# A change to a kernel

A Trainium2 kernel in raw Bass for eight cores. Each change is traced through the code before it is run; then its result is given, and at the end why.

## The inputs

From the reference program:

~~~python
D_MODEL = 1024
BATCH = 1
SEQ = 512
DEPTH = 1
MLA_HEADS = 8
MLA_NOPE = 64
MLA_ROPE = 32
MLA_V = 64
MLA_Q_RANK = 384
MLA_KV_RANK = 256
RET_HEADS = 4
RET_DK = 64
RET_DV = 128
RET_CHUNK = 128
FF_DIM = 2816
Q_BLOCK = 128
ROPE_BASE = 10000.0
NORM_EPS = 1e-6
GN_EPS = 1e-6
IN_SIZES = (MLA_Q_RANK, MLA_KV_RANK, MLA_ROPE,
            RET_HEADS * RET_DK, RET_HEADS * RET_DK, RET_HEADS * RET_DV, RET_HEADS * RET_DV,
            D_MODEL, D_MODEL)
IN_WIDTH = sum(IN_SIZES)
kernel_name = "hybrid_mla_retention_gated_macaron"
_drawn_inputs = setup_inputs
def setup_inputs(seed: int = 0) -> dict:
    key = jax.random.key(seed)
    ks = jax.random.split(key, 24)
    f32 = jnp.float32
    def w(k, shape, fan_in):
        return jax.random.normal(k, (DEPTH,) + shape, f32) * (fan_in ** -0.5)
    def gain(k, n):
        return 1.0 + 0.02 * jax.random.normal(k, (DEPTH, n), f32)
    return {
        "x": jax.random.normal(ks[0], (BATCH, SEQ, D_MODEL), f32),
        "positions": jnp.broadcast_to(jnp.arange(SEQ, dtype=jnp.int32), (BATCH, SEQ)),
        "ffn1_pre_w": gain(ks[1], D_MODEL),
        "ffn1_w1": w(ks[2], (D_MODEL, 2 * FF_DIM), D_MODEL),
        "ffn1_w2": w(ks[3], (FF_DIM, D_MODEL), FF_DIM),
        "ffn1_post_w": gain(ks[4], D_MODEL),
        "mix_pre_w": gain(ks[5], D_MODEL),
        "w_in": w(ks[6], (D_MODEL, IN_WIDTH), D_MODEL),
        "mla_q_norm_w": gain(ks[7], MLA_Q_RANK),
        "mla_w_uq": w(ks[8], (MLA_Q_RANK, MLA_HEADS * (MLA_NOPE + MLA_ROPE)), MLA_Q_RANK),
        "mla_kv_norm_w": gain(ks[9], MLA_KV_RANK),
        "mla_w_ukv": w(ks[10], (MLA_KV_RANK, MLA_HEADS * (MLA_NOPE + MLA_V)), MLA_KV_RANK),
        "ret_gn_w": gain(ks[11], RET_HEADS * RET_DV),
        "w_branch_mla": w(ks[12], (MLA_HEADS * MLA_V, D_MODEL), MLA_HEADS * MLA_V),
        "w_branch_ret": w(ks[13], (RET_HEADS * RET_DV, D_MODEL), RET_HEADS * RET_DV),
        "w_out": w(ks[14], (D_MODEL, D_MODEL), D_MODEL),
        "mix_post_w": gain(ks[15], D_MODEL),
        "ffn2_pre_w": gain(ks[16], D_MODEL),
        "ffn2_w1": w(ks[17], (D_MODEL, 2 * FF_DIM), D_MODEL),
        "ffn2_w2": w(ks[18], (FF_DIM, D_MODEL), FF_DIM),
        "ffn2_post_w": gain(ks[19], D_MODEL),
    }
def setup_inputs(seed=0):
    import zlib
    import numpy as np
    out = dict(_drawn_inputs(seed))
    spreads = {}
    factors = {'ffn1_post_w': 3.93,
     'mla_q_norm_w': 8.0,
     'mla_kv_norm_w': 8.0,
     'ret_gn_w': 32.568,
     'mix_post_w': 11.041,
     'ffn2_pre_w': 19.289,
     'ffn2_post_w': 34.744}
    for name, (base, spread) in spreads.items():
        noise = np.random.default_rng([zlib.crc32(name.encode()), seed]).standard_normal(out[name].shape)
        drawn = base * np.exp(spread * noise) if base else spread * noise
        out[name] = __import__('jax').numpy.asarray(drawn.astype(out[name].dtype))
    for name, factor in factors.items():
        out[name] = (out[name] * factor).astype(out[name].dtype)
    return out
~~~

## The kernel

This version passes the check below. Parts that the changes do not touch are left out, as marked.

~~~python
import math
import concourse.bass as bass
from concourse import mybir
F32 = mybir.dt.float32
F32R = mybir.dt.float32r
I32 = mybir.dt.int32
ACT = mybir.ActivationFunctionType
ALU = mybir.AluOpType
AX = mybir.AxisListType
CORES = 8
P = 128
D = 1024
KD = D // P
T = 512
TB = T // P
OWN = T // CORES
FF = 2816
NJ = FF // P
PART = [8, 7, 7]
PART0 = [0, 8, 15]
QR, KVR = 384, 256
NQ, NKV = QR // P, KVR // P
HEADS, NOPE, ROPE, DV = 8, 64, 32, 64
DQK = NOPE + ROPE
RH, RDK, RDV = 4, 64, 128
EPS = 1e-6
ROPE_BASE = 10000.0
MASKED = -1e30
HALF = D // 2
HP = HEADS // 2
QUARTER = HALF // 2
BY_COLUMN = [half * HP + c for c in range(HP) for half in range(2)]
UNIT = KD * P
W1_UNITS, W2_UNITS = 2 * NJ, len(PART) * KD
RING = 4
HALVES = [slice(0, T // 2), slice(T // 2, T)]
KV_UNITS = ["ckv0", "ckv1", "kr", "rk0", "rk1", "rv0", "rv1", "rv2", "rv3", "kn", "v"]
UF1 = 0
UM = UF1 + W1_UNITS + W2_UNITS
U_END = UM + len(KV_UNITS)
UNIT_OF = {name: UM + i for i, name in enumerate(KV_UNITS)}
W1_COLS = [512, 512, 384]
W1_COL0 = [0, 512, 1024]
OWN_PRODUCTS = ([("cqrq", KD, QR + RH * RDK, 2), ("rg", KD, RH * RDV, 4), ("gm", KD, D, 2), ("gr", KD, D, 2),
                 ("uq", NQ, HEADS * P, 2), ("br", 4, D, 2), ("bm", 4, D, 2), ("wo", KD, D, 2)]
                + [(f"w1_{i}", KD, 4 * w, 1) for i, w in enumerate(W1_COLS)] + [("w2", NJ, D, 2)])
OWN_UNITS = [(name, k0, min(step, rows - k0), width) for name, rows, width, step in OWN_PRODUCTS
# ... lines 48 to 51 left out
OWN_SIZE = 2048
RQ = RH * RDK
CQ0 = (QR + RQ) // 2
EARLY_SLOTS, SLOTS = 8, 15
RING_SLOTS, LATENT_SLOT, KEY_SLOTS, INPUT_SLOTS = (8, 9, 10, 11), 12, (13, 14), (15, 16)
EARLY_UNITS = [u[0] for u in OWN_UNITS].index("br")
SLOT_ORDER = [12, 6, 7, 0, 1, 9, 11, 2, 3, 4, 5, 8, 10, 13, 14]
SLOT_OF = [INPUT_SLOTS[n - OWN_UNIT0["uq"]] if u[0] == "uq" else
           n % EARLY_SLOTS if n < EARLY_UNITS else SLOT_ORDER[(n - EARLY_UNITS) % SLOTS]
           for n, u in enumerate(OWN_UNITS)]
TURN_OF = [SLOT_OF[:n + 1].count(SLOT_OF[n]) for n in range(len(OWN_UNITS))]
PRE1, POST1, PREM, CKV = 0, 1, 3, 5
SPLIT = {POST1: 1}
CHUNKS = [KD, KD, 1, KD, KD, NKV]
FIRST_HALF = (POST1, PREM)
SQ0 = [sum(CHUNKS[:n]) for n in range(len(CHUNKS) + 1)]
AS_IT_IS = (CKV,)
# ... lines 69 to 75 left out
NCOLS = _at
BY_UNIT = ["ckv0", "ckv1", "kr", "rk0", "rk1", "rvb0", "rvb1", "rvb2", "rvb3"]
PRODUCTS = [("ckv0", 0, 1), ("ckv1", 1, 1), ("kr", 2, 1), ("rk0", 3, 1), ("rown", 5, 1), ("rk1", 4, 1), ("cqrq", 5, 1),
# ... lines 79 to 86 left out
BY_MADE = [name for name, _, _ in PRODUCTS if name not in BY_UNIT]
BANK = {name: bank for name, bank, _ in PRODUCTS}
MADE = {name: i + 1 for i, name in enumerate(BY_MADE)}
READ = {name: sum(r for _, b, r in PRODUCTS[:i + 1] if b == bank) for i, (name, bank, _) in enumerate(PRODUCTS)}
READERS = {name: r for name, _, r in PRODUCTS}
RELEASE, _count = [], 0
LAST_PART = {"bm": "bm1", "wo": "wo1", "w1_0": "u0", "w1_1": "u1", "w1_2": "u2", "w2": "f"}
# ... lines 94 to 99 left out
def pi_parts(n):
    rest, out = 2 * math.pi, []
    for i in range(n):
        step = 2.0 ** (-9 - 12 * i)
        part = math.floor(rest / step) * step if i < n - 1 else rest
        out.append(part)
        rest -= part
    return out
def build(nc, x, pos, wf1, wkv, wown, cols, consts, rows, mask, decay, out):
    top = [-(-nc.sbuf_base // 128) * 128]
    def at(name, shape, dt, offset):
        return nc.alloc_sbuf_tensor_at(name, shape, dt, offset=offset)
    def place(name, shape, dt):
        size = (math.prod(shape[1:]) * 4 + 31) // 32 * 32
        top[0] += size
        return at(name, shape, dt, top[0] - size)
# ... lines 116 to 119 left out
    raw, whi, wlo = ([at(f"{n}{s}", [P, UNIT], dt, raw_at + 4 * UNIT * (RING * i + lies[s])) for s in range(RING)]
                     for i, (n, dt) in enumerate((("raw", F32), ("whi", F32R), ("wlo", F32R))))
    xh_at = top[0]
    xh = place("xh", [P, KD, T], F32R)
    xl = place("xl", [P, KD, T], F32R)
    fo = at("fo", [P, KD, T], F32, xh_at)
    sq = [place(f"sq{s}", [P, T], F32) for s in range(2)]
    av = [place(f"av{s}", [P, T], F32) for s in range(2)]
    acc_at = top[0]
    acc = place("acc", [P, T], F32)
    rsb = place("rsb", [P, T], F32)
# ... lines 131 to 146 left out
    hres = at("hres", [P, KD, T], F32, u + 90112)
# ... lines 148 to 199 left out
    psum = nc.alloc_psum_tensor("psum", [P, 8, T], F32)
    COL, BC, SECOND = 6, 7, 3
    def g(name, i=0, rows=slice(0, P)):
        return gain[rows, COLS[name] + i:COLS[name] + i + 1]
    def gains(name, n):
        return gain[:, COLS[name]:COLS[name] + n]
    sems = ("blank_ready first0 first1 first_hi first_lo raw0 raw1 raw2 raw3 cols_landed cst_landed hi_ready "
            "lo_ready unit_used x0 x1 x2 x3 x4 x5 x6 x7 xh_ready xl_ready sq_ready acc_ready col_ready "
            "rms_ready rc_ready dg_ready bc_ready rsb_ready rscol_ready gs_ready silu_ready sgr_ready a_ready "
            "ah_ready al_ready f_copied fs_ready h_ready pos_landed preloaded half_done chain act_chain "
# ... lines 210 to 214 left out
    S = {n: nc.alloc_semaphore(n) for n in sems}
    def s3(e, lhs_hi, lhs_lo, rhs_hi, rhs_lo, dst, start, stop):
        e.matmul(dst, lhs_hi, rhs_hi, start=start, stop=False, skip_group_check=True)
        e.matmul(dst, lhs_hi, rhs_lo, start=False, stop=False, skip_group_check=True)
        return e.matmul(dst, lhs_lo, rhs_hi, start=False, stop=stop, skip_group_check=True)
    def bank_free(e, name):
        before = READ[name] - READERS[name]
        if before:
            e.wait_ge(S[f"bank{BANK[name]}_read"], before)
    def made(e, name):
        e.wait_ge(S["made"], MADE[name])
    def frees(ins, name):
        ins.then_inc(S[f"bank{BANK[name]}_read"], 1)
    def was_read(e, name):
        e.wait_ge(S[f"bank{BANK[name]}_read"], READ[name])
    def of(name, rows=slice(0, P), cols=slice(0, T)):
        return psum[rows, BANK[name], cols]
    A, B = slice(0, OWN), slice(OWN, P)
    def o_block(i, rows):
        return of(f"o{i}", rows, slice(0, 2 * P)).rearrange("p (c t) -> p c t", c=2)[:, :, rows]
    def load(e, src, n0):
        if n0 >= RING:
            e.wait_ge(S["lo_ready"], n0 - RING + 1)
        e.dma_start(raw[n0 % RING][:], src).then_inc(S[f"raw{n0 % RING}"], 16)
    def load_half(e, src, n0, half):
        cols = slice(UNIT // 2 * half, UNIT // 2 * (half + 1))
        e.dma_start(raw[n0][:, cols], src[:, cols]).then_inc(S[f"raw{n0}" if half else f"first{n0}"], 16)
    def split_hi_half(e, n0, half):
        cols = slice(UNIT // 2 * half, UNIT // 2 * (half + 1))
        e.wait_ge(S[f"raw{n0}" if half else f"first{n0}"], 16)
        e.activation(whi[n0][:, cols], raw[n0][:, cols], ACT.Copy).then_inc(S["hi_ready" if half else "first_hi"], 1)
    def split_lo_half(e, n0, half):
        cols = slice(UNIT // 2 * half, UNIT // 2 * (half + 1))
        e.wait_ge(S["hi_ready" if half else "first_hi"], n0 + 1)
        e.tensor_tensor(wlo[n0][:, cols], raw[n0][:, cols], whi[n0][:, cols].bitcast(F32),
                        ALU.subtract).then_inc(S["lo_ready" if half else "first_lo"], 1)
    def split_hi(e, n0):
        if n0 >= U_END:
            return
        e.wait_ge(S[f"raw{n0 % RING}"], 16 * (n0 // RING + 1))
        if n0 >= RING:
            e.wait_ge(S["unit_used"], n0 - RING + 1)
        e.activation(whi[n0 % RING][:], raw[n0 % RING][:], ACT.Copy).then_inc(S["hi_ready"], 1)
    def split_lo(e, n0):
        if n0 >= U_END:
            return
        e.wait_ge(S["hi_ready"], n0 + 1)
        e.tensor_tensor(wlo[n0 % RING][:], raw[n0 % RING][:], whi[n0 % RING][:].bitcast(F32),
                        ALU.subtract).then_inc(S["lo_ready"], 1)
    def tile(n0, k):
        return whi[n0 % RING][:, P * k:P * k + P], wlo[n0 % RING][:, P * k:P * k + P]
    def blocks_of(n):
        return (0, 1) if n in FIRST_HALF else (2, 3) if n - 1 in FIRST_HALF else range(TB)
    def tokens_of(n):
        return slice(P * blocks_of(n)[0], P * (blocks_of(n)[-1] + 1))
    BY_HALVES = (PREM, PREM + 1)
    def square_at(n, i):
        return (sq + av)[i % 4] if n in BY_HALVES else sq[(SQ0[n] + i) % 2]
    def square(e, n, i, src, cols=slice(0, T)):
        slots = 4 if n in BY_HALVES else 2
        if i >= slots:
            e.wait_ge(S["acc_ready"], AC0[n] + i - slots + 1)
        elif n:
            e.wait_ge(S["col_ready"], n - 1 if n == PREM + 1 else n)
        if i == 2 and n == PREM:
            e.wait_ge(S["al_ready"], NJ)
        e.activation(square_at(n, i)[:, cols], src, ACT.Square).then_inc(S["sq_ready"], 1)
    def accumulate(e, n, i):
        if i == CHUNKS[n] - 1 and n in AS_IT_IS:
            return
        e.wait_ge(S["sq_ready"], SQ0[n] + i + 1)
        t = slice(0, T) if n == POST1 and i < KD - SPLIT[n] else tokens_of(n)
        src = square_at(n, i)[:, t]
        if i == 0 and n - 1 != POST1:
            if n:
                e.wait_ge(S["col_ready"], n - 1 if n == PREM + 1 else n)
            e.tensor_copy(acc[:, t], src).then_inc(S["acc_ready"], 1)
        else:
            e.wait_ge(S["acc_ready"], AC0[n] + i)
            e.tensor_tensor(acc[:, t], acc[:, t], src, ALU.add).then_inc(S["acc_ready"], 1)
    def sum_columns(e, n):
        if n:
            e.wait_ge(S["rms_ready"], n)
        last_sq = square_at(n, CHUNKS[n] - 1)
        sources = [acc, last_sq] if n in AS_IT_IS else [acc]
        e.wait_ge(S["acc_ready"], AC0[n + 1])
        for b in blocks_of(n):
            for i, src in enumerate(sources):
                if src is last_sq and b == blocks_of(n)[0]:
                    e.wait_ge(S["sq_ready"], SQ0[n + 1])
                mm = e.matmul(psum[:, COL, b:b + 1], src[:, P * b:P * b + P], ones[:, 0:1],
                              start=i == 0, stop=i == len(sources) - 1)
        mm.then_inc(S["col_ready"], 1)
    def root(e, n, width, halve=False):
        e.wait_ge(S["col_ready"], n + 1)
        if n:
            e.wait_ge(S["rc_ready"], n)
        c = slice(blocks_of(n)[0], blocks_of(n)[-1] + 1)
        e.activation(rms[:, c], psum[:, COL, c], ACT.Sqrt, bias=g("eps4" if halve else "eps"),
                     scale=(4.0 if halve else 1.0) / width).then_inc(S["rms_ready"], 1)
    def invert(e, n):
        e.wait_ge(S["rms_ready"], n + 1)
        if n:
            e.wait_ge(S["dg_ready"], n)
        c = slice(blocks_of(n)[0], blocks_of(n)[-1] + 1)
        e.reciprocal(rcol[:, c], rms[:, c]).then_inc(S["rc_ready"], 1)
        e.wait_ge(S["rc_ready"], n + 1)
        if n:
            e.wait_ge(S["bc_ready"], n)
        shape = [P, c.stop - c.start, P]
        e.tensor_tensor(dg[:, c, :], ident[:, None, :].broadcast_to(shape), rcol[:, c, None].broadcast_to(shape),
                        ALU.mult).then_inc(S["dg_ready"], 1)
    def broadcast(e, n):
        e.wait_ge(S["dg_ready"], n + 1)
        if n == PREM:
            e.wait_ge(S["fs_ready"], KD)
        elif n in (POST1, PREM + 1, CKV):
            e.wait_ge(S["rsb_ready"], {POST1: 1, PREM + 1: 2, CKV: 3}[n])
        b = SECOND if n == POST1 + 1 else BC
        t = tokens_of(n)
        e.matmul(psum[:, b, t], ones, dg[:].rearrange("p b t -> p (b t)")[:, t], start=True,
                 stop=True).then_inc(S["bc_ready"], 1)
    preloads = [0]
    def preload(e, func):
        if preloads[0]:
            e.wait_ge(S["preloaded"], preloads[0])
        e.activation(unread[:], g("eps"), func).then_inc(S["preloaded"], 1)
        preloads[0] += 1
    def keep_rs(e, n):
        e.wait_ge(S["bc_ready"], n + 1)
        if n == PREM:
            e.wait_ge(S["al_ready"], NJ)
        t = tokens_of(n)
        e.activation(rsb[:, t], psum[:, BC, t], ACT.Copy).then_inc(S["rsb_ready"], 1)
    PRE = ("pre1", "prem")
    def entered(s, half, k):
        return k + 1 if s == 0 else KD + KD * half + k + 1
    def enter_act(e, s, k, half=0):
        t = HALVES[half] if s else slice(0, T)
        if s == 0:
            if k == 0:
                e.wait_ge(S["cols_landed"], 16)
            e.wait_ge(S[f"x{k}"], 16)
        else:
            e.wait_ge(S["h_ready"], KD * half + k + 1)
        e.activation(xh[:, k, t], hres[:, k, t], ACT.Copy, scale=g(PRE[s], k)).then_inc(S["xh_ready"], 1)
        if s and half:
            square(e, PREM + 1, k, hres[:, k, t], t)
    def enter_dve(e, s, k, half=0):
        t = HALVES[half] if s else slice(0, T)
        e.wait_ge(S["xh_ready"], entered(s, half, k))
        e.scalar_tensor_tensor(out=xl[:, k, t], in0=hres[:, k, t], scalar=g(PRE[s], k),
                               in1=xh[:, k, t].bitcast(F32), op0=ALU.mult, op1=ALU.subtract).then_inc(S["xl_ready"], 1)
    def last_out(e, half):
        t = HALVES[half]
        src = psum[:, 5 - half, t]
        square(e, POST1 + half, KD - 1 if half == 0 else 0, src, t)
        e.activation(fo[:, KD - 1, t], src, ACT.Copy, scale=g("post1", KD - 1)).then_inc(S["f_copied"], 1)
    SPLIT_AT = (1, 5)
    SUM_AT, CAST_AT = (1, 3), (4, 6)
    LAG = 2
    WARM_START = 28
    block = nc.Block()
    with block as block:
        @block.sync
        def _(sp):
            load_half(sp, wf1[0], 0, 0)
            sp.dma_start(gain[:], cols).then_inc(S["cols_landed"], 16)
            for k in range(KD):
                sp.dma_start(hres[:, k, :], x[:, k, :]).then_inc(S[f"x{k}"], 16)
                if k == 0:
                    load_half(sp, wf1[1], 1, 0)
                if k == KD // 2 - 1:
                    for n in range(2):
                        load_half(sp, wf1[n], n, 1)
            load(sp, wf1[2], 2)
            sp.dma_start(cst[:], consts).then_inc(S["cst_landed"], 16)
            load(sp, wf1[3], 3)
            sp.dma_start(posi[:], pos).then_inc(S["pos_landed"], 16)
            for n in range(RING, UM):
                load(sp, wf1[n], n)
            for n in range(UM, UM + RING):
                load(sp, wkv[n - UM], n)
            def own(n):
                name, _, rows_in, width = OWN_UNITS[n]
                slot = SLOT_OF[n]
                if TURN_OF[n] > 1:
                    done, value = RELEASE[max(m for m in range(n) if SLOT_OF[m] == slot)]
                    sp.wait_ge(S[done], value)
                elif slot < EARLY_SLOTS:
                    sp.wait_ge(S["unit_used"], UM - 2 + (slot >= 2) + (slot >= 3))
                elif slot in INPUT_SLOTS:
                    sp.wait_ge(S["unit_used"], UNIT_OF["rv1"] + 1)
                elif slot in KEY_SLOTS:
                    made(sp, "s3")
                elif slot == LATENT_SLOT:
                    sp.wait_ge(S["cnl_ready"], NKV)
                    sp.wait_ge(S["rqT_ready"], 2)
                elif slot in RING_SLOTS[::2]:
                    made(sp, "v3")
                else:
                    sp.wait_ge(S["unit_used"], UNIT_OF["rv3"] + 1)
                size = rows_in * width
                sp.dma_start(wring[slot][:, 0:size], wown[n][:, 0:size]).then_inc(S[f"own{slot}"], 16)
            before = {UM + RING: 4, UM + RING + 3: EARLY_SLOTS - 4}
            early = iter(range(EARLY_SLOTS))
            for n in range(UM + RING, U_END):
                for _ in range(before.get(n, 0)):
                    own(next(early))
                load(sp, wkv[n - UM], n)
            sp.dma_start(maskb[:], mask).then_inc(S["mask_landed"], 16)
            sp.wait_ge(S["sin_ready"], 4)
            sp.dma_start(dec[:], decay).then_inc(S["dec_landed"], 16)
            sp.dma_start(postm_row[:], rows[:, 0, :]).then_inc(S["postm_landed"], 16)
            for n in range(EARLY_SLOTS, len(OWN_UNITS)):
                own(n)
                if n == EARLY_UNITS:
                    sp.dma_start(post2_row[:], rows[:, 1, :]).then_inc(S["post2_landed"], 16)
            for i in range(2):
                part = slice(QUARTER * i, QUARTER * (i + 1))
                sp.wait_ge(S["fin_ready"], i + 1)
                sp.dma_start(out[:, part], fin[:, part]).then_inc(S["out_landed"], 16)
            sp.wait_ge(S["out_landed"], 2 * 16)
        @block.tensor
        def _(pe):
            def first_units(s, n0, banks):
                for half in range(2 if s else 1):
                    t = HALVES[half] if s else slice(0, T)
                    lags = [LAG if s and half == 0 and c == 2 else 0 for c in range(len(banks))]
                    for step in range(KD + max(lags)):
                        if step < KD:
                            pe.wait_ge(S["xl_ready"], entered(s, half, step))
                        for c, dst in enumerate(banks):
                            k = step - lags[c]
                            if not 0 <= k < KD:
                                continue
                            if s == 0 and k == 0:
                                pe.wait_ge(S["first_lo"], n0 + c + 1)
                            if k == (0 if s else KD // 2) and half == 0:
                                pe.wait_ge(S["lo_ready"], n0 + c + 1)
                            hi, lo = tile(n0 + c, k)
                            mm = s3(pe, hi, lo, xh[:, k, t], xl[:, k, t], psum[:, dst, t], k == 0, k == KD - 1)
                            if k == KD - 1 and (half or not s):
                                mm.then_inc(S["unit_used"], 1)
                        if s and step == SUM_AT[half]:
                            sum_columns(pe, (POST1 + 1, PREM)[half])
                        if s and step == CAST_AT[half]:
                            broadcast(pe, (POST1 + 1, PREM)[half])
            def unit8(n0, dst, ks=range(KD)):
                if ks[0] == 0:
                    pe.wait_ge(S["lo_ready"], n0 + 1)
                for k in ks:
                    hi, lo = tile(n0, k)
                    mm = s3(pe, hi, lo, xh[:, k, :], xl[:, k, :], dst, k == 0, k == KD - 1)
                if ks[-1] == KD - 1:
                    mm.then_inc(S["unit_used"], 1)
            pe.wait_ge(S["blank_ready"], 1)
            for _ in range(WARM_START):
                pe.matmul(psum[:, BC, 0:P], rsb[:, 0:P], rsb[:, 0:P], start=True, stop=True)
            first_units(0, 0, (0, 2))
            unit8(2, psum[:, 1, :])
            unit8(3, psum[:, 3, :], range(1))
            pe.wait_ge(S["cst_landed"], 16)
            sum_columns(pe, PRE1)
            unit8(3, psum[:, 3, :], range(1, 3))
            broadcast(pe, PRE1)
            unit8(3, psum[:, 3, :], range(3, KD))
            for j in range(2, NJ):
                for up, done in enumerate(("gs_ready", "a_ready")):
                    pe.wait_ge(S[done], j - 1)
                    unit8(2 * j + up, psum[:, j % 2 + 2 * up, :])
            nb = W1_UNITS
            for m in range(KD - 1):
                if m >= 2:
                    pe.wait_ge(S["sq_ready"], SQ0[POST1] + m - 1)
                for part, tiles_in in enumerate(PART):
                    n0 = nb + 3 * m + part
                    pe.wait_ge(S["lo_ready"], n0 + 1)
                    if m < 2:
                        pe.wait_ge(S["al_ready"], PART0[part] + tiles_in)
                    for k in range(tiles_in):
                        j = PART0[part] + k
                        hi, lo = tile(n0, k)
                        mm = s3(pe, hi, lo, ah[:, j, :], al[:, j, :], psum[:, 4 + m % 2, :], j == 0, j == NJ - 1)
                    mm.then_inc(S["unit_used"], 1)
            n0 = nb + 3 * (KD - 1)
            tiles_of = [(n0 + part, k, k == n - 1) for part, n in enumerate(PART) for k in range(n)]
            for half in range(2):
                t = HALVES[half]
                pe.wait_ge(S["sq_ready"], SQ0[POST1] + KD - 2 + half)
                for j, (n, k, last) in enumerate(tiles_of):
                    if k == 0:
                        pe.wait_ge(S["lo_ready"], n + 1)
                    hi, lo = tile(n, k)
                    mm = s3(pe, hi, lo, ah[:, j, t], al[:, j, t], psum[:, 5 - half, t], j == 0, j == NJ - 1)
                    if half and last:
                        mm.then_inc(S["unit_used"], 1)
                    if half and j == 3:
                        sum_columns(pe, POST1)
# ... lines 514 to 517 left out
            def project(name, ks=range(KD)):
                if ks[0] == 0:
                    bank_free(pe, name)
                unit8(UNIT_OF[name], of(name), ks)
            first_units(1, UM, (0, 1, 2))
            pe.wait_ge(S["fs_ready"], 2 * KD)
            project("rk0", range(2))
            sum_columns(pe, PREM + 1)
# ... lines 526 to 534 left out
            def ret_values(i):
                n0 = UNIT_OF[f"rv{i}"]
                pe.wait_ge(S["lo_ready"], n0 + 1)
                for b in range(TB):
                    if i == 0:
                        bank_free(pe, f"rvb{b}")
                    for kk in range(2):
# ... lines 542 to 544 left out
                        mm = s3(pe, xh[:, k, blk], xl[:, k, blk], whi[n0 % RING][:, w], wlo[n0 % RING][:, w],
                                of(f"rvb{b}"), k == 0, k == KD - 1)
                mm.then_inc(S["unit_used"], 1)
            def own_rows(name):
                for n in range(OWN_UNIT0[name], len(OWN_UNITS)):
                    unit, k0, rows_in, width = OWN_UNITS[n]
                    if unit != name:
                        return
                    pe.wait_ge(S[f"own{SLOT_OF[n]}"], 16 * TURN_OF[n])
                    for r in range(rows_in):
                        yield k0 + r, wring[SLOT_OF[n]], r * width, r == rows_in - 1
            def own_product(name, lhs, widths):
                bank_free(pe, name)
                total = OWN_PRODUCTS[[p[0] for p in OWN_PRODUCTS].index(name)][1]
                for k, w, col, last in own_rows(name):
                    for rows_out, c0, width in ((A, 0, widths[0]), (B, widths[0], widths[1])):
                        mm = pe.matmul(of(name, rows_out, slice(0, width)), lhs(k), w[:, col + c0:col + c0 + width],
                                       start=k == 0, stop=k == total - 1, skip_group_check=True)
                    if last and k < total - 1:
                        mm.then_inc(S["own_used"], 1)
                mm.then_inc(S["made"], 1)
            def turn(name, src, n):
                for c in range(n):
                    mm = pe.transpose(of(name, cols=slice(P * c, P * c + P)), src(c), ident)
                return mm
            def pair_sum(name, parts, ready, count):
                bank_free(pe, name)
                pe.wait_ge(S[ready], count)
                for i, col in enumerate(parts):
                    mm = pe.matmul(of(name, cols=slice(0, 1)), pair, col, start=i == 0, stop=i == len(parts) - 1)
                mm.then_inc(S["made"], 1)
# ... lines 576 to 659 left out
            def turn_probs(c):
                bank_free(pe, f"pT{c}")
                pe.wait_ge(S["prob_ready"], c + 1)
                turn(f"pT{c}", lambda b: sm[:, c, P * b:P * b + P], TB).then_inc(S["made"], 1)
            def attend(i):
                bank_free(pe, f"o{i}")
                for c in range(2 * i, 2 * i + 2):
                    was_read(pe, f"pT{c}")
                    for b in range(TB):
                        mm = pe.matmul(of(f"o{i}", cols=slice(P * (c % 2), P * (c % 2) + P)),
                                       vtok[:, b, P * c:P * c + P], pT[c // 2][:, c % 2, b, :], start=b == 0,
                                       stop=b == TB - 1, skip_group_check=True)
                mm.then_inc(S["made"], 1)
# ... lines 673 to 677 left out
            def half_columns(name, lhs, units, i, start=True, stop=True):
                for n, (k, w, col, _) in enumerate(units):
                    if name == "bm" and i == 0 and k % 2 == 0:
                        was_read(pe, f"o{k // 2}")
                    for c0, rows_out in ((QUARTER * i, A), (HALF + QUARTER * i, B)):
                        mm = pe.matmul(of(f"{name}{i}", rows_out, slice(0, QUARTER)), lhs(k),
                                       w[:, col + c0:col + c0 + QUARTER], start=start and n == 0,
                                       stop=stop and n == len(units) - 1, skip_group_check=True)
                return mm
# ... lines 687 to 690 left out
            def turn_half(name, src, i):
                bank_free(pe, name)
                for c in range(2):
                    at_col = QUARTER * i + P * c
                    mm = pe.transpose(of(name, cols=slice(P * c, P * c + P)), src[:, at_col:at_col + P], ident)
                mm.then_inc(S["made"], 1)
            units = list(own_rows("wo"))
            def mixer_out(part, i):
                was_read(pe, f"mT{part}")
                return half_columns("wo", lambda n: mT[:, BY_COLUMN[n] % HP, BY_COLUMN[n] // HP, :],
                                    units[HP * part:HP * part + HP], i, start=part == 0, stop=part == 1)
# ... lines 702 to 713 left out
            def keep_clock(n):
                for _ in range(n):
                    pe.matmul(of("g0", cols=slice(0, P)), ident, ident, start=True, stop=True)
# ... lines 717 to 723 left out
            def turn_act(i):
                bank_free(pe, f"aT{i}")
                was_read(pe, f"u{i}")
                c0 = W1_COL0[i]
                turn(f"aT{i}", lambda c: act2[:, c0 + P * c:c0 + P * c + P], W1_COLS[i] // P).then_inc(S["made"], 1)
# ... lines 729 to 761 left out
            pair_sum("ssf", [fss[:]], "f_square", 1)
        @block.scalar
        def _(act):
            split_hi_half(act, 0, 0)
            for k in range(KD):
                enter_act(act, 0, k)
                if k == 0:
                    split_hi_half(act, 1, 0)
                if k == KD // 2 - 1:
                    for n in range(2):
                        split_hi_half(act, n, 1)
            for k in range(KD):
                square(act, PRE1, k, hres[:, k, :])
                if k in SPLIT_AT:
                    split_hi(act, 2 + SPLIT_AT.index(k))
            preload(act, ACT.Sqrt)
            root(act, PRE1, D)
            preload(act, ACT.Silu)
            keep_rs(act, PRE1)
            for j in range(NJ):
                c = j % 2
                split_hi(act, 4 + 2 * j)
                act.wait_ge(S["gs_ready"], j + 1)
                act.activation(sq[c][:], sq[c][:], ACT.Silu).then_inc(S["silu_ready"], 1)
                split_hi(act, 5 + 2 * j)
                act.wait_ge(S["a_ready"], j + 1)
                act.activation(ah[:, j, :], av[c][:], ACT.Copy).then_inc(S["ah_ready"], 1)
            for m in range(KD - 1):
                u0 = W1_UNITS + 3 * m
                split_hi(act, u0 + 4)
                split_hi(act, u0 + 5)
                act.wait_ge(S["unit_used"], u0 + 3)
                src = psum[:, 4 + m % 2, :]
                act.activation(fo[:, m, :], src, ACT.Copy, scale=g("post1", m)).then_inc(S["f_copied"], 1)
                square(act, POST1, m, src)
                split_hi(act, u0 + 6)
# ... lines 798 to 801 left out
            for half in range(2):
                for k in range(KD):
# ... lines 804 to 812 left out
                    if k == 3:
                        act.wait_ge(S["unit_used"], UM)
                        last_out(act, 1)
                    if k == 7:
# ... lines 817 to 889 left out
            def exponent(c):
                act.wait_ge(S["max_ready"], c + 1)
                act.activation(sm[:, c, :], sm[:, c, :], ACT.Exp, bias=nmx[:, c:c + 1], scale=scale,
                               accum_out=lsum[:, c:c + 1]).then_inc(S["exp_ready"], 1)
            def normal(c):
                act.wait_ge(S["inv_ready"], c + 1)
                act.activation(sm[:, c, :], sm[:, c, :], ACT.Copy, scale=linv[:, c:c + 1]).then_inc(S["prob_ready"], 1)
# ... lines 897 to 908 left out
            def own_root(name, roots, bias, scale):
                made(act, name)
                frees(act.activation(roots[:], of(name, cols=slice(0, 1)), ACT.Sqrt, bias=g(bias), scale=scale), name)
# ... lines 912 to 926 left out
            def gate(i):
                made(act, f"g{i}")
                act.wait_ge(S["h2_factor"], 1)
                if i >= 2:
                    was_read(act, f"u{i - 2}")
                w = slice(0, W1_COLS[i])
                frees(act.activation(silu2[:, i % 2, w], of(f"g{i}", cols=w), ACT.Silu, scale=hrec[:]), f"g{i}")
            def turned(i):
                made(act, f"aT{i}")
                w = slice(0, W1_COLS[i])
                j0 = W1_COL0[i] // P
                frees(act.activation(aT[:, j0:j0 + W1_COLS[i] // P, :].rearrange("p j t -> p (j t)"),
                                     of(f"aT{i}", cols=w), ACT.Copy), f"aT{i}")
# ... lines 940 to 945 left out
            made(act, "f")
            act.activation(sq[0][:], of("f"), ACT.Square, accum_out=fss[:]).then_inc(S["f_square"], 1)
            own_root("ssf", frms, "eps4", 4.0 / D)
        @block.vector
        def _(dve):
            chain = [0]
            def link(ins):
                chain[0] += 1
                ins.then_inc(S["chain"], 1)
                dve.wait_ge(S["chain"], chain[0])
# ... lines 956 to 970 left out
                        link(dve.scalar_tensor_tensor(out=a, in0=src[:], scalar=-part * f, in1=a,
                                                      op0=ALU.mult, op1=ALU.add))
                link(dve.tensor_scalar(a, a, 3.1415925, -3.1415925, ALU.min, ALU.max))
            split_lo_half(dve, 0, 0)
            for k in range(KD):
                enter_dve(dve, 0, k)
                if k == 0:
                    split_lo_half(dve, 1, 0)
                if k == KD // 2 - 1:
                    for n in range(2):
                        split_lo_half(dve, n, 1)
            for k in range(KD):
                accumulate(dve, PRE1, k)
                if k in SPLIT_AT:
                    split_lo(dve, 2 + SPLIT_AT.index(k))
            invert(dve, PRE1)
            dve.wait_ge(S["rsb_ready"], 1)
            for j in range(NJ):
                c = j % 2
                dve.wait_ge(S["unit_used"], 2 * j + 1)
                if j >= 2:
                    dve.wait_ge(S["a_ready"], j - 1)
                dve.tensor_tensor(sq[c][:], psum[:, c, :], rsb[:], ALU.mult).then_inc(S["gs_ready"], 1)
                split_lo(dve, 4 + 2 * j)
                dve.wait_ge(S["sgr_ready"], j + 1)
                dve.wait_ge(S["unit_used"], 2 * j + 2)
                dve.tensor_tensor(av[c][:], psum[:, 2 + c, :], av[c][:], ALU.mult).then_inc(S["a_ready"], 1)
                split_lo(dve, 5 + 2 * j)
                dve.wait_ge(S["ah_ready"], j + 1)
                dve.tensor_tensor(al[:, j, :], av[c][:], ah[:, j, :].bitcast(F32), ALU.subtract).then_inc(S["al_ready"], 1)
            for m in range(KD - 1):
                u0 = W1_UNITS + 3 * m
# ... lines 1003 to 1010 left out
            for half in range(2):
                t = HALVES[half]
                for k in range(KD + 2):
# ... lines 1014 to 1020 left out
                    if k < KD:
                        dve.wait_ge(S["fs_ready"], KD * half + k + 1)
                        dve.tensor_tensor(hres[:, k, t], hres[:, k, t], fo[:, k, t], ALU.add).then_inc(S["h_ready"], 1)
                    if half == 0 and k == 4:
                        accumulate(dve, POST1 + 1, 0)
# ... lines 1026 to 1033 left out
            def used(name):
                dve.wait_ge(S["unit_used"], UNIT_OF[name] + 1)
# ... lines 1036 to 1141 left out
            def inverse(c):
                dve.wait_ge(S["exp_ready"], c + 1)
                dve.reciprocal(linv[:, c:c + 1], lsum[:, c:c + 1]).then_inc(S["inv_ready"], 1)
# ... lines 1145 to 1153 left out
            def probs_turned(c):
                made(dve, f"pT{c}")
                frees(dve.tensor_copy(pT[c // 2][:, c % 2, :, :].rearrange("p b t -> p (b t)"), of(f"pT{c}")), f"pT{c}")
# ... lines 1157 to 1221 left out
        def _(pool):
            pool.memset(rsb[:], 0.0).then_inc(S["blank_ready"], 1)
            pool.wait_ge(S["rsb_ready"], 1)
            for j in range(NJ):
                c = j % 2
                pool.wait_ge(S["silu_ready"], j + 1)
                if j >= 2:
                    pool.wait_ge(S["al_ready"], j - 1)
                pool.tensor_tensor(av[c][:], sq[c][:], rsb[:], ALU.mult).then_inc(S["sgr_ready"], 1)
            split_lo(pool, UM + 1)
            split_lo(pool, UM + 2)
            for k in range(2 * KD):
                accumulate(pool, PREM + k // KD, k % KD)
                if k == KD - 1:
                    pool.wait_ge(S["lo_ready"], UM + 3)
                    split_lo(pool, UM + 3)
            pool.wait_ge(S["h_ready"], 2 * KD)
            pool.tensor_copy(hown[:].rearrange("p c h t -> p h c t"),
                             hres[:, :, 0:OWN].rearrange("p (h c) t -> p h c t", h=2)).then_inc(S["ho_ready"], 1)
            pool.tensor_tensor(ho[:], hres[:, :, 0:OWN], gains("prem", KD)[:, :, None].broadcast_to([P, KD, OWN]),
                               ALU.mult).then_inc(S["ho_ready"], 1)
            for n in range(UM + 4, U_END):
                split_lo(pool, n)
            pool.wait_ge(S["lo_ready"], U_END)
            made(pool, "uq")
            pool.wait_ge(S["kr_ready"], 1)
            pool.tensor_copy(kall[64:96, :, :], kr[64:96, None, :].broadcast_to([32, HEADS, T])
                             ).then_inc(S["kr_spread"], 1)
def kernel(**inputs):
# ... lines 1251 to 1254 left out
    def tiles(m, col_lists):
        t = m.reshape(-1, P, m.shape[1])
        return [np.ascontiguousarray(t[:, :, c].transpose(1, 0, 2).reshape(P, -1)) for c in col_lists]
    def ffn_units(w1, w2):
        order = []
        for j in range(NJ):
            order += [np.arange(P * j, P * j + P), FF + np.arange(P * j, P * j + P)]
        units = np.zeros((W1_UNITS + W2_UNITS, P, UNIT), w1.dtype)
        units[:W1_UNITS] = tiles(w1, order)
        for part, (k0, n) in enumerate(zip(PART0, PART)):
            units[W1_UNITS + part::len(PART), :, :n * P] = tiles(
                w2[P * k0:P * (k0 + n)], [np.arange(P * m, P * m + P) for m in range(KD)])
        return units
    w_in, uq, ukv = w["w_in"][0], w["mla_w_uq"][0], w["mla_w_ukv"][0]
    at = np.cumsum([0, QR, KVR, ROPE, RH * RDK, RH * RDK, RH * RDV, RH * RDV, D, D])
    half = ROPE // 2
    paired = [h for c in range(HP) for h in (c, c + HP)]
    def kv_unit(name):
        kind, i = name.rstrip("0123456789"), int(name[len(name.rstrip("0123456789")):] or 0)
        if kind in ("ckv", "rk"):
            return tiles(w_in, [at[{"ckv": 1, "rk": 4}[kind]] + P * i + np.arange(P)])[0]
        if kind == "kr":
            r = at[2] + np.arange(ROPE)
            return tiles(w_in, [np.concatenate([at[2] - 64 + np.arange(64), r, r[half:], r[:half]])])[0]
        if kind == "rv":
            return tiles(w_in[2 * P * i:2 * P * (i + 1)], [at[5] + np.arange(T)])[0]
        if kind == "kn":
            return tiles(ukv, [np.concatenate([(NOPE + DV) * h + np.arange(NOPE) for h in range(HEADS)])])[0]
        return tiles(ukv, [np.concatenate([(NOPE + DV) * h + NOPE + np.arange(DV) for h in paired])])[0]
# ... lines 1284 to 1299 left out
    cols = np.zeros((P, NCOLS), np.float32)
# ... lines 1301 to 1317 left out
    for core in range(CORES):
# ... lines 1319 to 1321 left out
        mask = np.tile(np.where(lag >= 0, 0.0, MASKED), (2, 1))
# ... lines 1323 to 1330 left out
    args = [nc.dram_tensor(n, in_maps[0][n].shape, mybir.dt.from_np(in_maps[0][n].dtype), kind="ExternalInput").ap()
            for n in ("x_t", "pos_b", "w_ffn1", "w_kv", "w_own", "cols", "consts", "rows", "mask", "decay")]
    args.append(nc.dram_tensor("out_tok", (P, HALF), F32, kind="ExternalOutput").ap())
# ... lines 1334 to 1338 left out
~~~

## The check

Each version is built for the chip and then run in the instruction-level simulator with its race detector on. The run must end, and the outputs must be finite and agree with the reference within bounds. A version can fail by a data race, a semaphore race, a deadlock, NaN or inf, wrong values, a read of memory that it has not written, or a refusal by the build. The simulator fills memory that was never written with NaN and refuses most reads of bytes that still belong to an earlier tile.

## Change 1, to the kernel above

~~~diff
--- before.py
+++ after.py
@@ -203,7 +203,7 @@
         return gain[rows, COLS[name] + i:COLS[name] + i + 1]
     def gains(name, n):
         return gain[:, COLS[name]:COLS[name] + n]
-    sems = ("blank_ready first0 first1 first_hi first_lo raw0 raw1 raw2 raw3 cols_landed cst_landed hi_ready "
+    sems = ("blank_ready first0 first1 first2 first3 first_hi first_lo raw0 raw1 raw2 raw3 cols_landed cst_landed hi_ready "
             "lo_ready unit_used x0 x1 x2 x3 x4 x5 x6 x7 xh_ready xl_ready sq_ready acc_ready col_ready "
             "rms_ready rc_ready dg_ready bc_ready rsb_ready rscol_ready gs_ready silu_ready sgr_ready a_ready "
             "ah_ready al_ready f_copied fs_ready h_ready pos_landed preloaded half_done chain act_chain "
@@ -236,18 +236,18 @@
         if n0 >= RING:
             e.wait_ge(S["lo_ready"], n0 - RING + 1)
         e.dma_start(raw[n0 % RING][:], src).then_inc(S[f"raw{n0 % RING}"], 16)
-    def load_half(e, src, n0, half):
-        cols = slice(UNIT // 2 * half, UNIT // 2 * (half + 1))
-        e.dma_start(raw[n0][:, cols], src[:, cols]).then_inc(S[f"raw{n0}" if half else f"first{n0}"], 16)
-    def split_hi_half(e, n0, half):
-        cols = slice(UNIT // 2 * half, UNIT // 2 * (half + 1))
-        e.wait_ge(S[f"raw{n0}" if half else f"first{n0}"], 16)
-        e.activation(whi[n0][:, cols], raw[n0][:, cols], ACT.Copy).then_inc(S["hi_ready" if half else "first_hi"], 1)
-    def split_lo_half(e, n0, half):
-        cols = slice(UNIT // 2 * half, UNIT // 2 * (half + 1))
-        e.wait_ge(S["hi_ready" if half else "first_hi"], n0 + 1)
-        e.tensor_tensor(wlo[n0][:, cols], raw[n0][:, cols], whi[n0][:, cols].bitcast(F32),
-                        ALU.subtract).then_inc(S["lo_ready" if half else "first_lo"], 1)
+    def piece(ring, k):
+        return ring[k // 2][:, RING * P * (k % 2):RING * P * (k % 2 + 1)]
+    def load_piece(e, k):
+        e.dma_start(piece(raw, k), wf1[k // 2][:, RING * P * (k % 2):RING * P * (k % 2 + 1)]).then_inc(
+            S[f"raw{k // 2}" if k % 2 else f"first{k // 2}"], 16)
+    def piece_hi(e, k):
+        e.wait_ge(S[f"raw{k // 2}" if k % 2 else f"first{k // 2}"], 16)
+        e.activation(piece(whi, k), piece(raw, k), ACT.Copy).then_inc(S["hi_ready" if k % 2 else "first_hi"], 1)
+    def piece_lo(e, k):
+        e.wait_ge(S["hi_ready" if k % 2 else "first_hi"], k // 2 + 1)
+        e.tensor_tensor(piece(wlo, k), piece(raw, k), piece(whi, k).bitcast(F32),
+                        ALU.subtract).then_inc(S["lo_ready" if k % 2 else "first_lo"], 1)
     def split_hi(e, n0):
         if n0 >= U_END:
             return
@@ -370,7 +370,8 @@
         src = psum[:, 5 - half, t]
         square(e, POST1 + half, KD - 1 if half == 0 else 0, src, t)
         e.activation(fo[:, KD - 1, t], src, ACT.Copy, scale=g("post1", KD - 1)).then_inc(S["f_copied"], 1)
-    SPLIT_AT = (1, 5)
+    def W1_BANK(j, up):
+        return 4 + up if j == 2 else j % 2 + 2 * up
     SUM_AT, CAST_AT = (1, 3), (4, 6)
     LAG = 2
     WARM_START = 28
@@ -378,18 +379,13 @@
     with block as block:
         @block.sync
         def _(sp):
-            load_half(sp, wf1[0], 0, 0)
+            load_piece(sp, 0)
             sp.dma_start(gain[:], cols).then_inc(S["cols_landed"], 16)
             for k in range(KD):
+                if k:
+                    load_piece(sp, k)
                 sp.dma_start(hres[:, k, :], x[:, k, :]).then_inc(S[f"x{k}"], 16)
-                if k == 0:
-                    load_half(sp, wf1[1], 1, 0)
-                if k == KD // 2 - 1:
-                    for n in range(2):
-                        load_half(sp, wf1[n], n, 1)
-            load(sp, wf1[2], 2)
             sp.dma_start(cst[:], consts).then_inc(S["cst_landed"], 16)
-            load(sp, wf1[3], 3)
             sp.dma_start(posi[:], pos).then_inc(S["pos_landed"], 16)
             for n in range(RING, UM):
                 load(sp, wf1[n], n)
@@ -437,28 +433,36 @@
             sp.wait_ge(S["out_landed"], 2 * 16)
         @block.tensor
         def _(pe):
-            def first_units(s, n0, banks):
-                for half in range(2 if s else 1):
-                    t = HALVES[half] if s else slice(0, T)
-                    lags = [LAG if s and half == 0 and c == 2 else 0 for c in range(len(banks))]
+            def first_units():
+                for k in range(KD):
+                    pe.wait_ge(S["lo_ready" if k % 2 else "first_lo"], k // 2 + 1)
+                    pe.wait_ge(S["xl_ready"], entered(0, 0, k))
+                    for c, dst in enumerate((0, 2, 1, 3)):
+                        w = slice(P * c, P * c + P)
+                        mm = s3(pe, piece(whi, k)[:, w], piece(wlo, k)[:, w], xh[:, k, :], xl[:, k, :],
+                                psum[:, dst, :], k == 0, k == KD - 1)
+                    if k % 2:
+                        mm.then_inc(S["unit_used"], 1)
+            def mixer_units(n0, banks):
+                for half in range(2):
+                    t = HALVES[half]
+                    lags = [LAG if half == 0 and c == 2 else 0 for c in range(len(banks))]
                     for step in range(KD + max(lags)):
                         if step < KD:
-                            pe.wait_ge(S["xl_ready"], entered(s, half, step))
+                            pe.wait_ge(S["xl_ready"], entered(1, half, step))
                         for c, dst in enumerate(banks):
                             k = step - lags[c]
                             if not 0 <= k < KD:
                                 continue
-                            if s == 0 and k == 0:
-                                pe.wait_ge(S["first_lo"], n0 + c + 1)
-                            if k == (0 if s else KD // 2) and half == 0:
+                            if k == 0 and half == 0:
                                 pe.wait_ge(S["lo_ready"], n0 + c + 1)
                             hi, lo = tile(n0 + c, k)
                             mm = s3(pe, hi, lo, xh[:, k, t], xl[:, k, t], psum[:, dst, t], k == 0, k == KD - 1)
-                            if k == KD - 1 and (half or not s):
+                            if k == KD - 1 and half:
                                 mm.then_inc(S["unit_used"], 1)
-                        if s and step == SUM_AT[half]:
+                        if step == SUM_AT[half]:
                             sum_columns(pe, (POST1 + 1, PREM)[half])
-                        if s and step == CAST_AT[half]:
+                        if step == CAST_AT[half]:
                             broadcast(pe, (POST1 + 1, PREM)[half])
             def unit8(n0, dst, ks=range(KD)):
                 if ks[0] == 0:
@@ -471,18 +475,17 @@
             pe.wait_ge(S["blank_ready"], 1)
             for _ in range(WARM_START):
                 pe.matmul(psum[:, BC, 0:P], rsb[:, 0:P], rsb[:, 0:P], start=True, stop=True)
-            first_units(0, 0, (0, 2))
-            unit8(2, psum[:, 1, :])
-            unit8(3, psum[:, 3, :], range(1))
+            first_units()
             pe.wait_ge(S["cst_landed"], 16)
             sum_columns(pe, PRE1)
-            unit8(3, psum[:, 3, :], range(1, 3))
+            unit8(4, psum[:, W1_BANK(2, 0), :], range(4))
             broadcast(pe, PRE1)
-            unit8(3, psum[:, 3, :], range(3, KD))
-            for j in range(2, NJ):
+            unit8(4, psum[:, W1_BANK(2, 0), :], range(4, KD))
+            unit8(5, psum[:, W1_BANK(2, 1), :])
+            for j in range(3, NJ):
                 for up, done in enumerate(("gs_ready", "a_ready")):
                     pe.wait_ge(S[done], j - 1)
-                    unit8(2 * j + up, psum[:, j % 2 + 2 * up, :])
+                    unit8(2 * j + up, psum[:, W1_BANK(j, up), :])
             nb = W1_UNITS
             for m in range(KD - 1):
                 if m >= 2:
@@ -519,7 +522,7 @@
                 if ks[0] == 0:
                     bank_free(pe, name)
                 unit8(UNIT_OF[name], of(name), ks)
-            first_units(1, UM, (0, 1, 2))
+            mixer_units(UM, (0, 1, 2))
             pe.wait_ge(S["fs_ready"], 2 * KD)
             project("rk0", range(2))
             sum_columns(pe, PREM + 1)
@@ -762,18 +765,12 @@
             pair_sum("ssf", [fss[:]], "f_square", 1)
         @block.scalar
         def _(act):
-            split_hi_half(act, 0, 0)
             for k in range(KD):
+                piece_hi(act, k)
                 enter_act(act, 0, k)
-                if k == 0:
-                    split_hi_half(act, 1, 0)
-                if k == KD // 2 - 1:
-                    for n in range(2):
-                        split_hi_half(act, n, 1)
-            for k in range(KD):
-                square(act, PRE1, k, hres[:, k, :])
-                if k in SPLIT_AT:
-                    split_hi(act, 2 + SPLIT_AT.index(k))
+                if k:
+                    square(act, PRE1, k - 1, hres[:, k - 1, :])
+            square(act, PRE1, KD - 1, hres[:, KD - 1, :])
             preload(act, ACT.Sqrt)
             root(act, PRE1, D)
             preload(act, ACT.Silu)
@@ -971,30 +968,25 @@
                         link(dve.scalar_tensor_tensor(out=a, in0=src[:], scalar=-part * f, in1=a,
                                                       op0=ALU.mult, op1=ALU.add))
                 link(dve.tensor_scalar(a, a, 3.1415925, -3.1415925, ALU.min, ALU.max))
-            split_lo_half(dve, 0, 0)
             for k in range(KD):
+                piece_lo(dve, k)
                 enter_dve(dve, 0, k)
-                if k == 0:
-                    split_lo_half(dve, 1, 0)
-                if k == KD // 2 - 1:
-                    for n in range(2):
-                        split_lo_half(dve, n, 1)
-            for k in range(KD):
+                if k > 1:
+                    accumulate(dve, PRE1, k - 2)
+            for k in range(KD - 2, KD):
                 accumulate(dve, PRE1, k)
-                if k in SPLIT_AT:
-                    split_lo(dve, 2 + SPLIT_AT.index(k))
             invert(dve, PRE1)
             dve.wait_ge(S["rsb_ready"], 1)
             for j in range(NJ):
                 c = j % 2
-                dve.wait_ge(S["unit_used"], 2 * j + 1)
+                dve.wait_ge(S["unit_used"], max(RING, 2 * j + 1))
                 if j >= 2:
                     dve.wait_ge(S["a_ready"], j - 1)
-                dve.tensor_tensor(sq[c][:], psum[:, c, :], rsb[:], ALU.mult).then_inc(S["gs_ready"], 1)
+                dve.tensor_tensor(sq[c][:], psum[:, W1_BANK(j, 0), :], rsb[:], ALU.mult).then_inc(S["gs_ready"], 1)
                 split_lo(dve, 4 + 2 * j)
                 dve.wait_ge(S["sgr_ready"], j + 1)
-                dve.wait_ge(S["unit_used"], 2 * j + 2)
-                dve.tensor_tensor(av[c][:], psum[:, 2 + c, :], av[c][:], ALU.mult).then_inc(S["a_ready"], 1)
+                dve.wait_ge(S["unit_used"], max(RING, 2 * j + 2))
+                dve.tensor_tensor(av[c][:], psum[:, W1_BANK(j, 1), :], av[c][:], ALU.mult).then_inc(S["a_ready"], 1)
                 split_lo(dve, 5 + 2 * j)
                 dve.wait_ge(S["ah_ready"], j + 1)
                 dve.tensor_tensor(al[:, j, :], av[c][:], ah[:, j, :].bitcast(F32), ALU.subtract).then_inc(S["al_ready"], 1)
@@ -1261,6 +1253,7 @@
             order += [np.arange(P * j, P * j + P), FF + np.arange(P * j, P * j + P)]
         units = np.zeros((W1_UNITS + W2_UNITS, P, UNIT), w1.dtype)
         units[:W1_UNITS] = tiles(w1, order)
+        units[:RING] = units[:RING].reshape(RING, P, KD, P).transpose(1, 2, 0, 3).reshape(P, RING, UNIT).transpose(1, 0, 2)
         for part, (k0, n) in enumerate(zip(PART0, PART)):
             units[W1_UNITS + part::len(PART), :, :n * P] = tiles(
                 w2[P * k0:P * (k0 + n)], [np.arange(P * m, P * m + P) for m in range(KD)])
~~~

### Trace

1. The hunks in order.
   - `sems`: adds `first2` and `first3`.
   - The half helpers become `piece`, `load_piece`, `piece_hi` and `piece_lo`, over `raw`, `whi`, `wlo` of ring slots 0..3 and the semaphores `first0..3`, `raw0..3`, `first_hi`, `hi_ready`, `first_lo`, `lo_ready`.
   - `SPLIT_AT` goes and `W1_BANK` comes: banks 4 and 5 for j = 2.
   - Sync queue: eight pieces interleaved with the x chunks; the loads of units 2 and 3 go.
   - Tensor queue: `first_units` becomes k-outer over banks 0, 2, 1, 3; `mixer_units` takes the second use; the prologue runs `unit8(4, ...)` around `broadcast(pe, PRE1)`.
   - Scalar and vector queues: pieces, entries, squares and accumulations interleaved; no split of units 2 or 3; banks through `W1_BANK`; waits of `max(RING, ...)`.
   - Host: the first four units of `ffn_units` are reordered.

2. Host layout. `reshape(RING, P, KD, P)` has axes (unit, partition, k, column). `transpose(1, 2, 0, 3)` gives (partition, k, unit, column), 8*4*128 = 4096 values per partition, cut into 4 rows of 1024. Ring r then holds k = 2r and 2r+1, each with four units of 128 columns. `piece(ring, k)` takes `ring[k // 2]` at 512*(k%2): for k = 0, ring 0, 0:512; k = 5, ring 2, 512:1024; k = 7, ring 3, 512:1024. The slice `w` at P*c is unit c. Units 0..3 are gate 0, up 0, gate 1, up 1, and banks (0, 2, 1, 3) match `W1_BANK(0,0)=0`, `(0,1)=2`, `(1,0)=1`, `(1,1)=3`. The right side is copied by its reshape before the assignment, so no overlap spoils it.

3. Load semaphores. Even pieces add 16 to `first{k//2}`, odd ones 16 to `raw{k//2}`. `split_hi(4)` waits `raw0` at 16*(4//4+1) = 32, which is piece 1 plus the load of unit 4. Likewise `raw3` reaches 32 by piece 7 and unit 7. Each piece has one DMA, and the next load on its `raw` semaphore is issued only behind the `lo_ready` wait that follows that piece's split, so no partial count is shared. The new names are in `sems`.

4. Do the counters agree at the end of the prologue? `hi_ready` and `lo_ready` rise on k = 1, 3, 5, 7, to 4 each; `first_hi` and `first_lo` on k = 0, 2, 4, 6. `piece_lo(5)` waits `hi_ready` at 3, the third odd piece. `first_units` at k = 2 waits `first_lo` at 2; at k = 7, `lo_ready` at 4. `unit_used` rises at k = 1, 3, 5, 7, when ring k//2 is finished, so `split_hi(4)` waiting `unit_used` at 1 reuses ring 0 only after pieces 0 and 1 were multiplied. The reload `load(sp, wf1[4], 4)` waits `lo_ready` at 1, which follows the last read of `raw[0]`. All agree.

5. Could the new interleaving of squares and sums lock ACT and DVE? ACT in trip k issues `piece_hi(k)`, `enter_act(k)`, `square(k-1)`. For k = 3, `square` with i = 2 waits `acc_ready` at 1, given by `accumulate(0)` in DVE trip 2. That needs `xh_ready` 3 (ACT trip 2) and `sq_ready` 1 (ACT trip 1). Trip 7: `square(6)` waits `acc_ready` 5, from `accumulate(4)` in DVE trip 6, which needs only ACT trip 6. After the loops, `accumulate(6)` and `(7)` follow squares 6 and 7. Every dependency points to an earlier trip.

6. Tensor prologue after `first_units`. `sum_columns(pe, PRE1)` waits `acc_ready` at `AC0[1]`, met by step 5, and raises `col_ready` to 1. Next comes `unit8(4, psum[:, W1_BANK(2, 0), :], range(4))`. With `ks[0] == 0` it runs `pe.wait_ge(S["lo_ready"], n0 + 1)`, which is `lo_ready` at 5. Step 4 leaves `lo_ready` at 4. Who provides the fifth increment, and does it depend on anything the tensor queue issues later?

7. The fifth increment is `split_lo(dve, 4 + 2 * j)` at j = 0. On the vector queue the order is `invert(dve, PRE1)`, then `dve.wait_ge(S["rsb_ready"], 1)`, then the j loop: wait `unit_used` at max(4, 1) = 4, the multiplication by `rsb`, and only then `split_lo(dve, 4)`. So it needs `rsb_ready` at 1.
   - `rsb_ready` first rises in `keep_rs(act, PRE1)`, which waits `S["bc_ready"]` at 1.
   - `bc_ready` rises in `broadcast(pe, PRE1)`, placed after `unit8(4, ..., range(4))`.
   
   The chain closes: PE waits `lo_ready` 5, DVE waits `rsb_ready` 1, ACT waits `bc_ready` 1, and PE has not reached the broadcast.

8. Is there a way out through another producer? Pool runs `split_lo(pool, UM + 1)` only after its own `rsb_ready` wait and the whole j loop on `silu_ready`. On ACT, `split_hi(act, 4)` stands in the j loop after `keep_rs(act, PRE1)`, so even `hi_ready` at 5, which `split_lo(4)` waits for, lies behind the same broadcast. The diff shows the vector lines from the pieces to the loop without a gap, and likewise on ACT. No printed line splits unit 4 sooner. Before the change the units around the broadcast were 2 and 3, and unit 3's split came in the square and accumulate loops through `SPLIT_AT`, ahead of `root` and `invert`. That early producer has gone, while the unit straddling the broadcast has become 4.

9. Can PE slip past the wait? The Trainium skill's TensorE page says that matmuls start and complete in program order and that only weight loads are pulled ahead. The broadcast is a later matmul on the same queue behind an unmet wait, so it cannot be issued. `dg_ready` reaching 1 does not help.

10. Remaining places. Banks 4 and 5 for j = 2 are next written by the second product at m = 0 and 1; m = 0, part 0 waits `al_ready` at 8, which follows both j = 2 reads. For j = 3, `gs_ready` 2 and `a_ready` 2 free banks 1 and 3. The floor of 4 on `unit_used` is right, since all four first banks finish only at k = 7. `mixer_units` keeps the old `s = 1` conditions: wait at k = 0 in half 0, increments in half 1. No earlier race appears in the printed prologue.

11. Weighing. The layout, counters and banks hold, but the cycle of steps 6 to 8 is present on every schedule and arises before the first gate product is read out. Forecast: the run stops with PE at `lo_ready` 5, DVE and Pool at `rsb_ready` 1, ACT at `bc_ready` 1, and sync soon after on a ring reload.

Verdict before the run: it deadlocks (chance of passing: 2 in 100).

### Result

The version deadlocked.

~~~text
DeadlockException: Deadlock detected!
simulate(): machine quiescent with 41 timeline(s) still parked — deadlock:
  core 0 I-200: parked on SemWait { wait: SyncWait { sync_type: semaphore, id: 114, ant_name: Some("lo_ready"), wait_mode: sem_ge_imm, wait_value: Some(5), wait_reg: None }, receive_overhead_ns: 0 }
  core 0 I-3307: parked on SemWait { wait: SyncWait { sync_type: semaphore, id: 132, ant_name: Some("bc_ready"), wait_mode: sem_ge_imm, wait_value: Some(1), wait_reg: None }, receive_overhead_ns: 8 }
  core 0 I-3932: parked on SemWait { wait: SyncWait { sync_type: semaphore, id: 133, ant_name: Some("rsb_ready"), wait_mode: sem_ge_imm, wait_value: Some(1), wait_reg: None }, receive_overhead_ns: 11 }
  core 0 I-4648: parked on SemWait { wait: SyncWait { sync_type: semaphore, id: 133, ant_name: Some("rsb_ready"), wait_mode: sem_ge_imm, wait_value: Some(1), wait_reg: None }, receive_overhead_ns: 8 }
  core 0 I-622: parked on SemWait { wait: SyncWait { sync_type: semaphore, id: 114, ant_name: Some("lo_ready"), wait_mode: sem_ge_imm, wait_value: Some(5), wait_reg: None }, receive_overhead_ns: 29 }
[cut]
~~~

## Trying a fix

Steps 6 to 8 found this fault: I-200 is PE's weight load and matmul side at `lo_ready` 5, I-3307 is ACT at `bc_ready` 1, and I-3932 and I-4648 are DVE and Pool at `rsb_ready` 1. `broadcast(pe, PRE1)` must come before any wait for unit 4.

~~~diff
--- before.py
+++ after.py
@@ -479,7 +479,6 @@
             pe.wait_ge(S["cst_landed"], 16)
             sum_columns(pe, PRE1)
-            unit8(4, psum[:, W1_BANK(2, 0), :], range(4))
             broadcast(pe, PRE1)
-            unit8(4, psum[:, W1_BANK(2, 0), :], range(4, KD))
+            unit8(4, psum[:, W1_BANK(2, 0), :])
             unit8(5, psum[:, W1_BANK(2, 1), :])
             for j in range(3, NJ):
~~~

The broadcast needs only `dg_ready` 1, which follows `col_ready` 1 through `root` and `invert`. It releases ACT, DVE and Pool, whose first trip splits units 4 and 5 with `unit_used` already at 4. Units 6 and 7 follow in trip 1, so `j = 3` proceeds. No count or address changes. The remaining risk is a race or an overlap in left-out lines that the deadlock hid; the printed waits show none. Chance of passing: 91 in 100.

The patched version passed the check.

The pass confirms that moving the broadcast cures the cycle in the simulator; it was not run on a chip. It gives up the first four tiles of unit 4 ahead of the broadcast. The cause's "I-200 is PE's" is likely false: numbers rise in block order, so I-200 is likely sync and I-622 PE. Its "must come before" is too strong: splitting unit 4 ahead of `root` and `invert` also opens the cycle.

## Why change 1 failed

The rule, that no wait may need a count whose producer lies behind that wait, comes from the code's in-order queues. The old kernel kept it: the unit across the broadcast was unit 3, and `SPLIT_AT` split it before `root` and `invert`. The Trainium skill's debugging page lists unsatisfiable waits as a cause of hangs, so a chip would hang too (not run).

The trace in hindsight. The forecast was right, and by the true cause. Steps 6 to 8 decided it, and they hold in their conclusion.

Two sentences are too wide. Step 5 ends by saying that every dependency points to an earlier trip, yet DVE trip k waits for ACT trip k, as `enter_dve(dve, 0, k)` in trip 2, ahead of `accumulate(0)` on that queue, shows with its wait for `xh_ready` 3. The ACT waits on DVE do point to earlier DVE trips, which still leaves no cycle. In step 8 the diff stops on ACT at `preload(act, ACT.Silu)`; the lines from there to the loop are in the printed kernel.

Steps 5 and 6 use `AC0`, whose definition is left out. The stop fits step 5, since ACT had passed its squares and `root` and stood at the wait for the broadcast. The patched version keeps the host layout, `W1_BANK` and `max(RING, ...)`, and it passed, so what steps 2, 3 and 10 found sound held in the simulator. No second fault appeared behind the deadlock.

To carry over. When a change moves work forward on an in-order queue, or puts other work in its place, find the instruction that raises each semaphore count the work waits for. Then check that this producer does not wait, directly or through other queues, for anything that stands behind that work on its queue; here that was the broadcast.
